# Two-layer transformer with retention, window attention, memory attention and MLPs

A Trainium2 kernel in Tile, and a series of changes to it. Each change is traced through the code, then its result is given.

The kernel keeps the activations `xs` in SBUF with features on partitions and runs four phases: layer A, an MLP, layer B and a second MLP. Projections split each fp32 operand into a high and a low F32R part and sum three TensorE products in PSUM, while the vector, scalar and GpSimd engines evacuate, normalise and split. In layer B, `run` steps Python generators in the order of the letters of `ORDER_B`, and that fixes the order in which instructions are traced and in which dependencies are seen. Tiles come from tagged pools with a fixed number of slots, PSUM from the eight banks in `BANKS`, and all semaphores are generated from the traced reads and writes. `side_by_side` adds edges that fix the order in which TensorE takes matmuls on the two 64-row halves.

## The inputs

The reference program's inputs, by name, type and shape:

~~~text
x_prompt: float32 [1, 512, 1024]
x_sample: float32 [8, 1, 1024]
cache_mem_k: float32 [2, 8, 256, 4, 64]
cache_mem_v: float32 [2, 8, 256, 4, 64]
state_ret: float32 [1, 8, 6, 128, 128]
cache_swa_k: float32 [8, 128, 4, 64]
cache_swa_v: float32 [8, 128, 4, 64]
mem_prompt: float32 [1, 256, 1024]
norm_mix: float32 [2, 1024]
w_in_a: float32 [1, 1024, 3328]
w_out_a: float32 [1, 1024, 1024]
w_in_b: float32 [1, 1024, 1024]
w_out_b: float32 [1, 1024, 1024]
attn_sinks: float32 [1, 12]
norm_mem: float32 [2, 1024]
w_mem_kv: float32 [2, 1024, 512]
norm_kv: float32 [1024]
w_kv: float32 [1024, 512]
norm_mlp: float32 [2, 1024]
w_up: float32 [2, 1024, 4096]
w_down: float32 [2, 4096, 1024]
norm_final: float32 [1024]
~~~

## The kernel

This version passes the check below. Parts that the changes do not touch are left out, as marked.

~~~python
import itertools
import math
from contextlib import ExitStack, contextmanager
from functools import partial
import numpy as np
import concourse.bacc as bacc
import concourse.bass as bass
import concourse.tile as tile
from concourse import mybir
from concourse.bass_utils import run_bass_kernel_spmd
F32 = mybir.dt.float32
F32R = mybir.dt.float32r
I32 = mybir.dt.int32
AF = mybir.ActivationFunctionType
ALU = mybir.AluOpType
AX = mybir.AxisListType
P = 128
D = 1024
KT = D // P
T = 512
NB = 8
TT = T + NB
HALVES = (slice(0, T // 2), slice(T // 2, TT))
EVEN = TT // 2
MEM = 256
RH = 6
NCH = T // P
SH = 12
FFG = 4
FK = 8
UK = KT // 2
EPS = 1e-6
NEG = -1e30
DK = P ** -0.5
SCALE = 64 ** -0.5
RS = -8192.0
ROLE_7 = ('mm', 'mm', 'ws')
BUFS_F = dict(blk=2, u=5, t=5, ws=2)
ROLE_D = ('wt', 'ot')
ORDER_F = "uddudduddudd"
ENG_UL = "vvvvvvvv"
ENG_T = "vvvp"
ENG_L = "vvpppvp"
ENG_R = dict(a='ppppvppv', m='pppppppv', f='pppppppv', b='vvvvvpvv', y='vppppppv')
ENG_B = "pvvvvvvv"
ENG_W = "pvppppvp"
BUFS_W = dict(wr=3, wh=3, wl=3)
BUFS_A = dict(blk=2, qkv=6, wp=2, mp=4, wpT=3, qw=1, kvs=1, ld=5)
BANKS = dict(mm=3, ws=2, wt=2, ot=1)
ORDER_A = "mhhhmhhhshkkhshkhshshkkkakhaakghhaghhhggghg"
ROLE_W = "mm"
BUFS_B = dict(blk=2, wp=3, mp=4, wpT=6, ld=5)
TAIL_P = (3, 5, 7)
STORES = ((1, 3, 5, 7), (0, 2, 4, 7))
KEEP = 4
POOL_W = (1, 4, 5)
POOL_N = (0, 1)
ORDER_B = "kasakkskasqqsaqwqwqwwqWwWWwWooSSSoSowWWowoWWoo"
def alibi_slopes(n):
    def pow2(m):
        start = 2.0 ** (-8.0 / m)
        return [start ** (i + 1) for i in range(m)]
    if math.log2(n).is_integer():
        s = pow2(n)
    else:
        c = 2 ** int(math.floor(math.log2(n)))
        s = pow2(c) + pow2(2 * c)[0::2][: n - c]
    return np.asarray(s, np.float32)
SLOPES = alibi_slopes(SH)
LOG_G = np.log1p(-(2.0 ** (-5.0 - np.arange(RH)))).astype(np.float32)
G1 = [float(x) for x in np.exp(LOG_G)]
GC = [float(x) for x in np.exp(np.float32(P) * LOG_G)]
def head_of(blk, half):
    return 6 * (blk // 3) + 3 * half + blk % 3
GAINS = ("mix0", "mix1", "mem0", "mem1", "kv", "mlp0", "mlp1", "final")
def constants():
# ... lines 77 to 83 left out
    for j in range(4):
        for h in range(SH):
            sb[32 * j + h] = -SLOPES[h] * (P - np.arange(P + 1, dtype=np.float32))
    for b in range(NB):
        msk[b, b // 4, 32 * (b % 4):32 * (b % 4) + 32] = 1.0
    groups = {
        "c": {"ident": np.eye(P), "ones": np.ones((P, 1))},
        "ca": {"decay": (dec * DK).transpose(1, 0, 2), "wq": np.broadcast_to(wq[None], (P, RH, P)),
               "wk": np.exp((P - 1.0 - idx)[:, None] * LOG_G[None, :]) * DK},
# ... lines 93 to 95 left out
CONSTS = constants()
def build(tc, d, o):
    nc = tc.nc
    with ExitStack() as ctx:
        pool = lambda name, bufs, **kw: ctx.enter_context(tc.tile_pool(name=name, bufs=bufs, **kw))
# ... lines 101 to 109 left out
        def phase(name, **tags):
            with tc.tile_pool(name=name, bufs=1) as w:
                now["w"], now["tags"] = w, tags
                yield
        def ps(name, role):
            return pp.tile([P, 512], F32, name=name, tag=role, bufs=banks[role])
        def half(name, dt=F32, shape=None):
            return hp.tile(shape or [P, 4, TT], dt, name=name, tag="half")
        def blk(name, shape=None, tag="blk", dt=F32):
            return now["w"].tile(shape or [P, TT], dt, name=name, tag=tag, bufs=now["tags"][tag])
        def ld(name, shape):
            return blk(name, shape, "ld")
        def engine(choice, i, turn=0):
            return nc.gpsimd if choice[len(choice) // 2 * (turn % 2) + i] == "p" else nc.vector
        def small(name, shape, tag=None):
            return sp.tile(shape, F32, name=name, tag=tag or name)
        f = lambda ap: ap.bitcast(F32)
        v2 = lambda ap: ap.rearrange("p (a b) -> p a b", a=2)
        class Pair:
            def __init__(self, name):
                self.name, self.t = name, {}
            def _at(self, part, kt):
                k = part, kt // 4
                if k not in self.t:
                    self.t[k] = half(f"{self.name}{part}{kt // 4}", F32R)
                return self.t[k][:, kt % 4, :]
            def hi(self, kt, sl=slice(0, TT), rows=slice(0, P)):
                return self._at("h", kt)[rows, sl]
            def lo(self, kt, sl=slice(0, TT), rows=slice(0, P)):
                return self._at("l", kt)[rows, sl]
            def put(self, kt, src, sl=slice(0, TT), rows=slice(0, P), eng=nc.vector):
                nc.scalar.copy(out=self.hi(kt, sl, rows), in_=src)
                eng.tensor_sub(out=self.lo(kt, sl, rows), in0=src, in1=f(self.hi(kt, sl, rows)))
        gains = cp.tile([P, len(GAINS), KT], F32, name="gains")
        sinks = cp.tile([P, SH + 1], F32, name="sinks")
        xs = cp.tile([P, KT, TT], F32, name="xs")
        x = [xs[:, kt, :] for kt in range(KT)]
        nc.sync.dma_start(out=gains, in_=d["gains"])
        def const(group, get):
            n = sum(a.shape[1] for a in CONSTS[group].values())
            t = get([P, n], F32, name=group)
            nc.sync.dma_start(out=t, in_=d[group])
            out, i = [], 0
            for a in CONSTS[group].values():
                out.append(t[:, i:i + a.shape[1]])
                i += a.shape[1]
            return out
        ident, ones = const("c", cp.tile)
        def gain(name, kt):
            return gains[:, GAINS.index(name), kt:kt + 1]
        def chunk(src, n, name, place=None, eng=nc.vector, by=None):
            raw = wp.tile([P, n], F32, name=f"{name}r", tag="wr", bufs=BUFS_W["wr"])
            wh, wl = place or (wp.tile([P, n], F32R, name=f"{name}{i}", tag=f"w{i}", bufs=BUFS_W[f"w{i}"]) for i in "hl")
            def fill(s=slice(0, n)):
                nc.sync.dma_start(out=raw[:, s], in_=src[:, s])
                if by:
                    w = raw.rearrange("p (k c) -> p k c", k=KT)
                    nc.gpsimd.tensor_tensor(out=w, in0=w, in1=gains[:, GAINS.index(by), :].unsqueeze(2).to_broadcast([P, KT, n // KT]),
                                            op=ALU.mult)
                nc.scalar.copy(out=wh[:, s], in_=raw[:, s])
                eng.tensor_sub(out=wl[:, s], in0=raw[:, s], in1=f(wh[:, s]))
            return (wh, wl), fill
        def weights(*args, **kw):
            w, fill = chunk(*args, **kw)
            fill()
            return w
        def part(name, s, role="mm"):
            return ps(f"{name}{s}", role)[:, :HALVES[s].stop - HALVES[s].start]
        def product(t, w, act, b, s, order, nb, k):
            wh, wl = w
            for kt in order:
                ws = slice((b * len(k) + kt) * P, (b * len(k) + kt + 1) * P)
                for m, (w, a) in enumerate(((wh, act.hi), (wh, act.lo), (wl, act.hi))):
                    nc.tensor.matmul(t, w[:, ws], a(kt, HALVES[s]), start=kt == k[0] and m == 0, stop=kt == k[-1] and m == 2)
        def project(src, act, name, order=range(KT), nb=1, by=None):
            w = weights(src, len(order) * nb * P, name, by=by)
            for b in range(nb):
                for s, ts in enumerate(HALVES):
                    t = part(f"{name}{b}", s)
                    product(t, w, act, b, s, order, nb, order)
                    yield b, ts, t
        def split(a, kt, g):
            nc.scalar.mul(out=a.hi(kt), in_=x[kt], mul=gain(g, kt))
            nc.vector.scalar_tensor_tensor(
                out=a.lo(kt), in0=x[kt], scalar=gain(g, kt), in1=f(a.hi(kt)), op0=ALU.mult, op1=ALU.subtract)
        def cut(op, j, src, eng):
            h, l = op[:, 0, j, :], op[:, 1, j, :]
            nc.scalar.copy(out=h, in_=src)
            eng.tensor_sub(out=l, in0=src, in1=f(h))
        def operands(name, g, scale):
            op, first = {}, {}
            left, right = slice(0, EVEN), slice(EVEN, TT)
            def combine(i, j, x0, x1, alu):
                t = blk(f"{name}t{i}{j}", [P, EVEN], "t")
                engine(ENG_T, (5, 7, 6, 4).index(i)).tensor_tensor(out=t, in0=x0, in1=x1, op=alu)
                put(i, j, t)
                return t
            def put(i, j, src):
                if i not in op:
                    op[i] = half(f"{name}{i}", F32R, [P, 2, UK, EVEN])
                cut(op[i], j, src, engine(ENG_L, i - 1))
# ... lines 211 to 226 left out
        def times(t, w, op, more=False):
            nj = op.shape[2]
            for j in range(nj):
                c = slice(j * P, j * P + P)
                for m, (i, a) in enumerate(((0, 0), (0, 1), (1, 0))):
                    nc.tensor.matmul(t, w[i][:, c], op[:, a, j, :], start=not more and j == 0 and m == 0,
                                     stop=j == nj - 1 and m == 2, skip_group_check=more)
        def seven(src, op, u, name, turn):
            n = UK * P
            raw = [wp.tile([P, KT * P], F32, name=f"{name}r{i}", tag="wr", bufs=BUFS_W["wr"]) for i in range(2)]
# ... lines 237 to 240 left out
            def parts(ids, t):
                h, l = (wp.tile([P, KT * P], F32R, name=f"{name}{i}{ids[0]}", tag=f"w{i}", bufs=BUFS_W[f"w{i}"]) for i in "hl")
                c = slice(0, len(ids) * n)
                nc.scalar.copy(out=h[:, c], in_=t)
                engine(ENG_UL, (1, 5, 3, 4).index(ids[0]), turn).tensor_sub(out=l[:, c], in0=t, in1=f(h[:, c]))
                for i, k in enumerate(ids):
                    ws[k] = h[:, i * n:i * n + n], l[:, i * n:i * n + n]
            def total(i, x0, x1, alu):
                engine(ENG_W, i, turn).tensor_tensor(out=s[i], in0=x0, in1=x1, op=alu)
# ... lines 250 to 292 left out
        class Rms:
            def __init__(self, n, cw, name, tag, direct=False):
                self.n, self.cw, self.name, self.tag, self.direct = n, cw, name, tag, direct
                self.sums = [blk(f"{name}acc", [P, n], tag)]
            def add(self, kt, src):
                acc = self.sums[0]
                sq = acc if kt == 0 else blk(f"{self.name}sq{kt}", [P, self.n], self.tag)
                nc.scalar.square(out=sq, in_=src)
                if kt == KT - 1 and self.direct:
                    self.sums.append(sq)
                elif kt:
                    engine(ENG_R[self.name[0]], 0 if self.direct else kt).tensor_add(out=acc, in0=acc, in1=sq)
            def finish(self, before=None):
# ... lines 306 to 319 left out
                r = rp.tile([P, n], F32, name=f"{name}r", tag="rms")
# ... lines 321 to 329 left out
        def rms(name, tag="blk"):
            m = Rms(TT, TT // 5, name, tag)
            for kt in range(KT):
                m.add(kt, x[kt])
            return m
        def evac(out, ts, t, r, scale=1.0):
            nc.vector.scalar_tensor_tensor(out=out[:, ts], in0=t, scalar=scale, in1=r[:, ts], op0=ALU.mult, op1=ALU.mult)
        def normed(m, jobs):
            y, r = m.finish()
            for out, scale in jobs:
                nc.vector.scalar_tensor_tensor(out=out, in0=out, scalar=scale, in1=r, op0=ALU.mult, op1=ALU.mult)
            now["norm"] = y, r
            return r
        def first(m, jobs, scale=1.0, by=None):
            for src, act, name, out in jobs:
                for _, ts, t in project(src, act, name, by=by):
                    nc.scalar.copy(out=out[:, ts], in_=t)
            return normed(m, [(j[-1], scale) for j in jobs])
        def residual(mb, ts, t):
            nc.vector.tensor_add(out=x[mb][:, ts], in0=t, in1=x[mb][:, ts])
        memkv, memx, ca, cb = {}, {}, {}, {}
        def mem_load():
            t = half("memx", shape=[P, KT, MEM])
            nc.sync.dma_start(out=t, in_=d["memT"])
            memx["x"] = [t[:, kt, :] for kt in range(KT)]
        def mem_rms():
            m = Rms(MEM, P, "mem", "qkv")
            for kt in range(KT):
                m.add(kt, memx["x"][kt])
            rt, r = m.finish()
            memx["rt"] = now["w"].tile([P, 2], F32, name="mem_rt")
            memx["r"] = now["w"].tile([P, MEM], F32, name="mem_r")
            nc.vector.tensor_scalar(out=memx["rt"], in0=rt, scalar1=1.0 / RS, scalar2=None, op0=ALU.mult)
            nc.vector.tensor_copy(out=memx["r"], in_=r)
        def mem_kv(l):
            mh = half(f"mh{l}", F32R, [P, KT, MEM])
            ml = half(f"ml{l}", F32R, [P, KT, MEM])
            for kt in range(KT):
                if kt == KT // 2:
                    yield
                g, m = gain(f"mem{l}", kt), memx["x"][kt]
                nc.scalar.mul(out=mh[:, kt, :], in_=m, mul=g)
                nc.vector.scalar_tensor_tensor(
                    out=ml[:, kt, :], in0=m, scalar=g, in1=f(mh[:, kt, :]), op0=ALU.mult, op1=ALU.subtract)
            keep = cp if l else now["w"]
            kT = keep.tile([P, 2, MEM], F32, name=f"memk{l}")
            v = keep.tile([P, 2, MEM], F32, name=f"memv{l}")
            for mb in range(2):
                wh, wl = weights(d["w_mem_kv"][l, mb], KT * P, f"wmk{l}{mb}")
                t = ps(f"memk{l}{mb}", "mm")[:, :MEM]
                for kt in range(KT):
                    ws = slice(kt * P, kt * P + P)
                    for m, (w, a) in enumerate(((wh, mh), (wh, ml), (wl, mh))):
                        nc.tensor.matmul(t, w[:, ws], a[:, kt, :], start=kt == 0 and m == 0, stop=kt == KT - 1 and m == 2)
                nc.vector.tensor_mul(out=kT[:, mb, :], in0=t, in1=memx["r"])
                yield
            t = [ps(f"memv{l}{s}", "mm")[:, :MEM] for s in range(2)]
            for i in range(2):
                wh, wl = weights(d["w_mem_kv"][l, 2 + i], KT * P, f"wmv{l}{i}")
                for s in range(2):
                    ms = slice(s * P, s * P + P)
                    for n in range(KT // 2):
                        kt, ws = KT // 2 * i + n, slice(n * MEM, n * MEM + MEM)
                        for m, (a, w) in enumerate(((mh, wh), (ml, wh), (mh, wl))):
                            nc.tensor.matmul(t[s], a[:, kt, ms], w[:, ws], start=kt == 0 and m == 0, stop=kt == KT - 1 and m == 2)
            for s in range(2):
                nc.scalar.mul(out=v[:, s, :], in_=t[s], mul=memx["rt"][:, s:s + 1])
            nc.gpsimd.dma_start(out=o["mem_k"][l], in_=kT)
            nc.gpsimd.dma_start(out=o["mem_v"][l], in_=v)
            memkv[l] = (kT, v)
            yield
        def side_by_side(*pairs):
            last = None
            for pair in pairs:
                for m in reversed(pair):
                    i = m()
                    if last is not None:
                        tc.add_manual_dep(i.ins, last.ins.name, mybir.DependencyInfo(
                            mybir.DependencyClass.NoSync, mybir.DependencyReason.DATA), reason="side by side")
                    last = i
        def mem_attention(l, qm, out):
            kT, v = memkv[l]
            rows = [slice(0, 64), slice(64, P)]
            for bl in range(2):
                p = {}
                for qp in range(2):
                    s = [ps(f"ms{l}{bl}{hh}{qp}", "ws").rearrange("p (b m) -> p b m", b=2) for hh in range(2)]
                    side_by_side(*([partial(nc.tensor.matmul, s[hh][:, b, :], qm[bl][r, (2 * qp + b) * P:(2 * qp + b + 1) * P], kT[r, bl, :],
                                            start=True, stop=True) for hh, r in enumerate(rows)] for b in range(2)))
                    for hh in range(2):
                        t = p[hh, qp] = blk(f"p{l}{bl}{hh}{qp}", [P, 2, MEM], "mp")
                        nm, sm, ri = (small(n, [P, 2]) for n in ("nm", "sm", "ri"))
                        nc.vector.tensor_reduce(out=nm, in_=s[hh], axis=AX.X, op=ALU.max, negate=True)
                        for b in range(2):
                            nc.scalar.activation(out=t[:, b, :], in_=s[hh][:, b, :], func=AF.Exp,
                                                 bias=nm[:, b:b + 1], accum_out=sm[:, b:b + 1])
                        nc.vector.reciprocal(out=ri, in_=sm)
                        for b in range(2):
                            nc.vector.tensor_scalar(out=t[:, b, :], in0=t[:, b, :], scalar1=ri[:, b:b + 1], scalar2=None, op0=ALU.mult)
                yield
                pv = ps(f"mo{l}{bl}", "ot")
                for mh in range(2):
                    pT = []
                    for hh in range(2):
                        t = ps(f"mt{l}{bl}{hh}{mh}", "wt")
                        for qb in range(NCH):
                            nc.tensor.transpose(t[:, qb * P:qb * P + P], p[hh, qb // 2][:, qb % 2, mh * P:mh * P + P], ident)
                        pT.append(blk(f"mpT{l}{bl}{hh}{mh}", [P, T], "wpT"))
                        (nc.scalar.copy if hh else nc.vector.tensor_copy)(out=pT[hh], in_=t)
                    side_by_side([partial(nc.tensor.matmul, pv[r, :], v[:, mh, (2 * bl + hh) * 64:(2 * bl + hh) * 64 + 64], pT[hh],
                                          start=mh == 0, stop=mh == 1) for hh, r in enumerate(rows)])
                out.put(6 + bl, pv, slice(0, T))
                yield
        def mem_sample(l, qm, out):
            qdm = now["w"].tile([P, 2, NB, 32], F32, name="qdm")
            nc.gpsimd.memset(qdm, 0.0)
            for bl in range(2):
                for hh in range(2):
                    r = slice(64 * hh, 64 * hh + 64)
                    nc.vector.tensor_copy(out=qdm[r, bl, :, 2 * bl + hh], in_=qm[bl][r, T:TT])
            for g in range(2):
                s = ps(f"ss{l}{g}", "ws")[:, 0:MEM]
                for j in range(4):
                    kc = ld(f"kc{l}{g}{j}", [P, 2, MEM])
                    nc.sync.dma_start(out=kc, in_=d["mem_k"][l, :, 4 * g + j])
                    for bl in range(2):
                        nc.tensor.matmul(s[32 * j:32 * j + 32, :], qdm[:, bl, 4 * g + j, :], kc[:, bl, :],
                                         start=bl == 0, stop=bl == 1, tile_position=(0, 32 * j))
                p = blk(f"sp{l}{g}", [P, MEM], "wp")
                nm, sm, ri = (small(n, [P, 1]) for n in ("snm", "ssm", "sri"))
                nc.vector.tensor_reduce(out=nm, in_=s, axis=AX.X, op=ALU.max, negate=True)
                nc.scalar.activation(out=p, in_=s, func=AF.Exp, bias=nm, accum_out=sm)
                nc.vector.reciprocal(out=ri, in_=sm)
                nc.vector.tensor_scalar(out=p, in0=p, scalar1=ri, scalar2=None, op0=ALU.mult)
                yield
                t = ps(f"st{l}{g}", "wt")[:, 0:MEM]
                for mh in range(2):
                    nc.tensor.transpose(t[:, mh * P:mh * P + P], p[:, mh * P:mh * P + P], ident)
                pT = blk(f"spT{l}{g}", [P, 2, P], "wpT")
                nc.vector.tensor_copy(out=pT.rearrange("p a b -> p (a b)"), in_=t)
                ov = ps(f"sv{l}{g}", "ot")[:, 0:MEM]
                for j in range(4):
                    vc = ld(f"vc{l}{g}{j}", [P, 2, MEM])
                    nc.sync.dma_start(out=vc, in_=d["mem_v"][l, :, 4 * g + j])
                    for mh in range(2):
                        nc.tensor.matmul(ov[32 * j:32 * j + 32, :], pT[:, mh, 32 * j:32 * j + 32], vc[:, mh, :],
                                         start=mh == 0, stop=mh == 1, tile_position=(0, 32 * j))
                osb = blk(f"so{l}{g}", [P, MEM], "wp")
                nc.scalar.copy(out=osb, in_=ov)
                tv = ps(f"sx{l}{g}", "wt")[:, 0:MEM].rearrange("p (l j c) -> p l j c", l=2, j=4)
                for bl in range(2):
                    nc.tensor.transpose(tv[:, bl], osb[:, bl * P:bl * P + P], ident)
                res = small("mres", [P, 2, 4])
                for bl in range(2):
                    for hh in range(2):
                        r = slice(64 * hh, 64 * hh + 64)
                        nc.vector.tensor_copy(out=res[r, bl, :], in_=tv[r, bl, :, 2 * bl + hh])
                for bl in range(2):
                    out.put(6 + bl, res[:, bl, :], slice(T + 4 * g, T + 4 * g + 4))
                yield
        def retention(h, q, k, v, out):
# ... lines 491 to 514 left out
            S = blk(f"S{h}", [P, NCH, P], "wpT")
# ... lines 516 to 523 left out
            for g in range(2):
# ... lines 525 to 532 left out
                nc.vector.tensor_tensor(out=kv, in0=t, in1=ks[:, gs].unsqueeze(2).to_broadcast([P, 4, P]), op=ALU.mult)
                nc.vector.scalar_tensor_tensor(out=s0[g], in0=s0[g], scalar=G1[h], in1=kv, op0=ALU.mult, op1=ALU.add)
                nc.gpsimd.dma_start(out=o["ret_s"][:, h, gs], in_=s0[g])
            NG = NCH + 2
            to, ts = ps(f"ro{h}", "ot"), ps(f"rp{h}", "ws")
            for n in range(NCH):
                nc.tensor.matmul(to[:, n * P:n * P + P], st[:, n, :], vtok[:, n, :], start=True, stop=n == 0)
                if n:
                    nc.tensor.matmul(to[:, n * P:n * P + P], qw[:, n - 1, :], S[:, n - 1, :], start=False, stop=True)
            for b in range(NB):
                j, g = b % 4, b // 4
                nc.tensor.matmul(ts[32 * j:32 * j + 32, g * P:g * P + P], q[:, T + b:T + b + 1].to_broadcast([P, 32]),
                                 s0[g][:, j, :], start=True, stop=True, tile_position=(0, 32 * j))
            sl = lambda n: to[:, n * P:n * P + P] if n < NCH else ts[:, (n - NCH) * P:(n - NCH) * P + P]
            bs = small("bs", [P, NG, 6])
            mv = small("mv", [P, NG, 2])
            for n in range(NG):
                nc.vector.bn_stats(out=bs[:, n, :], in_=sl(n))
                nc.vector.bn_aggr(out=mv[:, n, :], in_=bs[:, n, :])
            a, y = (small(f"gn{i}", [P, NG]) for i in "ay")
            nc.vector.tensor_scalar(out=a, in0=mv[:, :, 1], scalar1=EPS, scalar2=None, op0=ALU.add)
            rsqrt(y, a)
            nc.vector.tensor_scalar(out=y, in0=y, scalar1=1.0 / RS, scalar2=None, op0=ALU.mult)
            on = blk(f"on{h}", [P, NCH, P], "wp"), blk(f"op{h}", [P, 2, P], "kvs")
            for n in range(NG):
                nc.vector.tensor_scalar(out=on[n // NCH][:, n % NCH, :], in0=sl(n), scalar1=mv[:, n, 0:1], scalar2=y[:, n:n + 1],
                                        op0=ALU.subtract, op1=ALU.mult)
            tx, ty = ps(f"rx{h}", "wt"), ps(f"ry{h}", "wt")
            for n in range(NG):
                nc.tensor.transpose((tx if n < NCH else ty)[:, (n % NCH) * P:(n % NCH) * P + P], on[n // NCH][:, n % NCH, :], ident)
            nc.scalar.copy(out=out[:, 0:T], in_=tx)
            nc.vector.tensor_copy(out=out[:, T:TT].rearrange("p (g j) -> p g j", g=2),
                                  in_=ty[:, 0:2 * P].rearrange("p (g j c) -> p g j c", g=2, j=4)[:, :, :, 0])
        def win_pair(kb, q, kT, vt, out, role):
            rows = [slice(0, 64), slice(64, P)]
            for qb in range(NCH):
                qs = slice(qb * P, qb * P + P)
                k0 = 0 if qb else P
                ks = slice((qb - 1) * P + k0, qb * P + P)
                kbs = range(k0 // P, 2)
                ot = ps(f"wo{kb}{qb}", "ot")
                s = [[ps(f"ws{kb}{qb}{hh}{i}", role if i else "ws").rearrange("p (b m) -> p b m", b=2) for i in range(2)]
                     for hh in range(2)]
                sv = [[s[hh][i // 2][:, i % 2, k0:] for i in range(3)] for hh in range(2)]
                side_by_side(*([partial(nc.tensor.matmul, sv[hh][i], q[3 * kb + i][r, qs], kT[r, ks], start=True, stop=True)
                                for hh, r in enumerate(rows)] for i in range(3)))
                p = blk(f"wp{kb}{qb}", [P, 6, 2 * P], "wp")
                pv = p[:, :, k0:]
                for j in range(6):
                    nc.vector.scalar_tensor_tensor(out=pv[:, j, :], in0=cb["nd"][:, k0:], scalar=float(SLOPES[6 * kb + j]),
                                                   in1=sv[j // 3][j % 3], op0=ALU.mult, op1=ALU.add)
                m, nm, sm, es = (small(f"w{i}", [P, 6]) for i in ("m", "nm", "sm", "es"))
                sk = sinks[:, 6 * kb:6 * kb + 6]
                nc.vector.tensor_reduce(out=m, in_=pv, axis=AX.X, op=ALU.max)
                nc.vector.tensor_max(out=m, in0=m, in1=sk)
                nc.vector.tensor_scalar(out=nm, in0=m, scalar1=-1.0, scalar2=None, op0=ALU.mult)
                nc.vector.tensor_sub(out=es, in0=sk, in1=m)
                nc.scalar.activation(out=es, in_=es, func=AF.Exp)
                for j in range(6):
                    nc.scalar.activation(out=pv[:, j, :], in_=pv[:, j, :], func=AF.Exp, bias=nm[:, j:j + 1],
                                         accum_out=sm[:, j:j + 1])
                nc.vector.tensor_add(out=sm, in0=sm, in1=es)
                nc.vector.reciprocal(out=sm, in_=sm)
                for j in range(6):
                    (nc.gpsimd if j % 3 in POOL_N else nc.vector).tensor_scalar(
                        out=pv[:, j, :], in0=pv[:, j, :], scalar1=sm[:, j:j + 1], scalar2=1.0, op0=ALU.mult, op1=ALU.mult)
                yield
                for kk in kbs:
                    pT = []
                    for hh in range(2):
                        t = ps(f"wt{kb}{qb}{hh}{kk}", "wt")
                        for i in range(3):
                            nc.tensor.transpose(t[:, i * P:i * P + P], p[:, 3 * hh + i, kk * P:kk * P + P], ident)
                        pT.append(blk(f"wpT{kb}{qb}{hh}{kk}", [P, 3 * P], "wpT"))
                        nc.scalar.copy(out=pT[hh], in_=t[:, 0:3 * P])
                    side_by_side([partial(nc.tensor.matmul, ot[r, 0:3 * P], vt[:, qb - 1 + kk, (2 * kb + hh) * 64:(2 * kb + hh) * 64 + 64],
                                          pT[hh], start=kk == k0 // P, stop=kk == 1) for hh, r in enumerate(rows)])
                for i in range(3):
                    out.put(3 * kb + i, ot[:, i * P:i * P + P], qs)
                yield
        def win_sample(q, kT, vs, out):
            for i in range(6):
                for hh in range(2):
                    r = slice(64 * hh, 64 * hh + 64)
                    nc.vector.tensor_copy(out=cb["qdw"][r, i // 3, :, head_of(i, hh)], in_=q[i][r, T:TT])
            tn = ps("wsn", "wt")[0:NB, 0:MEM]
            for i in range(2):
                nc.tensor.transpose(tn[:, i * P:i * P + P], vs[:, i, :], ident)
            vn = small("wvn", [NB, MEM])
            nc.vector.tensor_copy(out=vn, in_=tn)
            nc.gpsimd.dma_start(out=o["swa_vs"][P - 1], in_=vn)
            for g in range(2):
                s = ps(f"wss{g}", "ws")[:, 0:P + 1]
                for j2 in range(2):
                    b0 = 4 * g + 2 * j2
                    kc = ld(f"kwc{g}{j2}", [P, 2, 2, P + 1])
                    nc.sync.dma_start(out=kc[:, :, :, 0:P], in_=d["swa_k"][:, :, b0:b0 + 2])
                    for kb in range(2):
                        nc.vector.tensor_copy(out=kc[:, kb, :, P], in_=kT[kb][:, T + b0:T + b0 + 2])
                    nc.gpsimd.dma_start(out=o["swa_ks"][:, :, b0:b0 + 2], in_=kc[:, :, :, 1:P + 1])
                    for j in range(2 * j2, 2 * j2 + 2):
                        for kb in range(2):
                            nc.tensor.matmul(s[32 * j:32 * j + 32, :], cb["qdw"][:, kb, 4 * g + j, :], kc[:, kb, j % 2, :],
                                             start=kb == 0, stop=kb == 1, tile_position=(0, 32 * j))
                p = blk(f"wsp{g}", [P, P + 1], "wp")
                nc.vector.tensor_add(out=p, in0=s, in1=cb["sbias"])
                m, nm, sm, es = (small(f"ws{i}", [P, 1]) for i in ("m", "nm", "sm", "es"))
                sk = sinks[:, SH:SH + 1]
                nc.vector.tensor_reduce(out=m, in_=p, axis=AX.X, op=ALU.max)
                nc.vector.tensor_max(out=m, in0=m, in1=sk)
                nc.vector.tensor_scalar(out=nm, in0=m, scalar1=-1.0, scalar2=None, op0=ALU.mult)
# ... lines 644 to 679 left out
        def mlp(l, last):
# ... lines 681 to 684 left out
            def up(g, hid):
                for n in range(0, FK, 2):
                    u = [blk(f"u{l}{g}{n}{i}", tag="u") for i in range(2)]
                    seven([d["w_up"][l, g * FK + n + i] for i in range(2)], op, u, f"u{l}{g}{n}", n // 2)
                    if not r:
                        r.append(m.finish(before)[1])
                    for i in range(2):
                        nc.vector.scalar_tensor_tensor(out=u[i], in0=u[i], scalar=0.0, in1=r[0], op0=ALU.max, op1=ALU.mult)
                        nc.scalar.square(out=u[i], in_=u[i])
                        hid.put(n + i, u[i])
                    yield
            def down(g, hid):
                for mb in range(KT):
                    w = weights(d["w_down"][l, g, mb], FK * P, f"d{l}{g}{mb}")
                    for s, ts in enumerate(HALVES):
                        t = part(f"d{l}{g}{mb}", s, ROLE_D[s])
                        product(t, w, hid, 0, s, range(FK), 1, range(FK))
                        residual(mb, ts, t)
                    yield
# ... lines 704 to 722 left out
            high = now["w"].tile([P, 4, 4, TT], F32R, name=f"hid{l}")
            def room(g):
                hid = Pair(f"hid{l}{g}")
                if g % 2:
                    hid.t.update({(part, i): high[:, 2 * j + i] for j, part in enumerate("hl") for i in range(2)})
                return hid
# ... lines 729 to 735 left out
            else:
                for _ in down(FFG - 1, hids[FFG - 1]):
                    pass
        def run(order, **work):
            for w in order:
                next(work[w], None)
            for w in work.values():
                for _ in w:
                    pass
        def layer_a():
# ... lines 746 to 776 left out
            def heads():
                for h in range(RH):
                    qkv = [blk(f"{s}{h}", tag="qkv") for s in "qkv"]
                    for i in range(3):
                        for _, ts, t in project(d["w_in_a"][2 + 3 * h + i], a, f"qkv{h}{i}"):
                            evac(qkv[i], ts, t, r)
                        if i < 2:
                            yield
                    retention(h, *qkv, oret[h])
                    yield
            def gate(h):
                gt = blk(f"gt{h}")
                for _, ts, t in project(d["w_in_a"][20 + h], a, f"ga{h}"):
                    evac(gt, ts, t, r, 0.5)
                th = blk(f"th{h}")
                nc.scalar.activation(out=th, in_=gt, func=AF.Tanh)
                nc.vector.scalar_tensor_tensor(out=gt, in0=th, scalar=1.0, in1=gt, op0=ALU.add, op1=ALU.mult)
                nc.vector.tensor_mul(out=gt, in0=gt, in1=oret[h])
                out.put(h, gt)
            def memory():
                mem_load()
                yield
                mem_rms()
                yield
            run(ORDER_A, h=heads(), g=(gate(h) for h in range(RH)), m=memory(), k=(step for l in range(2) for step in mem_kv(l)),
                s=mem_sample(0, qm, out), a=mem_attention(0, qm, out))
            for mb in range(KT):
                for _, ts, t in project(d["w_out_a"][mb], out, f"oa{mb}", [6, 7, 0, 1, 2, 3, 4, 5]):
                    residual(mb, ts, t)
        def layer_b():
            b = Pair("b")
            for kt in range(KT):
                b.put(kt, x[kt], eng=engine(ENG_B, kt))
            m = rms("b", "wp")
            r = None
            sb = now["w"].tile
            cb["qdw"] = sb([P, 2, NB, 32], F32, name="qdw")
            nc.gpsimd.memset(cb["qdw"], 0.0)
            cb["nd"], cb["sbias"], msk = const("cb", sb)
            cb["msk"] = msk.rearrange("p (g q) -> p g q", g=2)
            qb_ = [half(f"qb{i}") for i in range(2)]
            q = [qb_[i // 4][:, i % 4, :] for i in range(8)]
            qm = q[6:8]
            kvb = half("kvb", shape=[P, 4 * TT])
            kT = [kvb[:, i * TT:(i + 1) * TT] for i in range(2)]
            vt = kvb[:, 2 * TT:2 * TT + NCH * MEM].rearrange("p (n e) -> p n e", n=NCH)
            vT = [blk(f"vT{i}") for i in range(2)]
            vs = small("vs", [P, 2, NB])
            out = Pair("ob")
            def project_kv(i):
                for _, ts, t in project(d["w_kv"][i], b, f"kv{i}", by="kv"):
                    evac((kT + vT)[i], ts, t, r)
                if i == 1:
                    nc.gpsimd.dma_start(out=o["swa_kp"],
                                        in_=kvb[:, 0:2 * TT].rearrange("p (i t) -> p i t", i=2)[:, :, T - P:T])
                if i == 3:
                    for n in range(2):
                        t = ps(f"vtokp{n}", "wt")
                        for m in range(2):
                            for i in range(2):
                                nc.tensor.transpose(t[:, m * MEM + i * P:m * MEM + i * P + P],
                                                    vT[i][:, (2 * n + m) * P:(2 * n + m + 1) * P], ident)
                        nc.scalar.copy(out=vt[:, 2 * n:2 * n + 2, :].rearrange("p b e -> p (b e)"), in_=t)
                    nc.gpsimd.dma_start(out=o["swa_vp"], in_=vt[:, NCH - 1, :])
                    for i in range(2):
                        nc.vector.tensor_copy(out=vs[:, i, :], in_=vT[i][:, T:TT])
            def project_q(i):
                for _, ts, t in project(d["w_in_b"][i], b, f"qb{i}", by="mix1"):
                    evac(q[i], ts, t, r, SCALE)
            r = first(m, [(d["w_in_b"][6 + i], b, f"qb{6 + i}", qm[i]) for i in range(2)], SCALE, "mix1")
            src = lambda mb: (d["w_out_b"][mb], KT * P, f"ob{mb}")
            order = [6, 7, 0, 1, 2, 3, 4, 5]
            ahead = []
            def project_out(mb, s):
                if s == 0:
                    t = half(f"obw{mb}", F32R, [P, 2, KT * P]) if mb < KEEP else None
                    ahead.append(weights(*src(mb), t if t is None else [t[:, 0], t[:, 1]], nc.gpsimd if mb in POOL_W else nc.vector))
                t = part(f"ob{mb}", s)
                product(t, ahead[mb], out, 0, s, order, 1, order)
                residual(mb, HALVES[s], t)
            run(ORDER_B, k=(project_kv(i) for i in range(4)), q=(project_q(i) for i in range(6)),
                w=win_pair(0, q, kT[0], vt, out, ROLE_W), W=win_pair(1, q, kT[1], vt, out, ROLE_W),
                s=mem_sample(1, qm, out), S=win_sample(q, kT, vs, out), a=mem_attention(1, qm, out),
                o=(project_out(mb, 0) for mb in range(KEEP + 3)))
            for mb in range(KEEP + 3):
                project_out(mb, 1)
            for mb in range(KEEP + 3, KT):
                for _, ts, t in project(d["w_out_b"][mb], out, f"ob{mb}", order):
                    residual(mb, ts, t)
        def final(m, s, ts):
            r = m.finish()[1]
            for kt in range(KT):
                y = x[kt][:, ts]
                (nc.vector if s and kt not in TAIL_P else nc.gpsimd).tensor_mul(out=y, in0=y, in1=r)
                if kt in STORES[s]:
                    k = slice(max((i for i in STORES[s] if i < kt), default=-1) + 1, kt + 1)
                    nc.sync.dma_start(out=o["yT"][:, k, ts], in_=xs[:, k, ts])
                yield
        with phase("A", **BUFS_A):
            layer_a()
        with phase("FA", **BUFS_F):
            mlp(0, False)
        with phase("B", **BUFS_B):
            layer_b()
        with phase("FB", **BUFS_F):
            mlp(1, True)
OUTS = {
    "yT": (P, KT, TT), "ret_p": (P, RH, P), "ret_s": (P, RH, NB, P), "swa_kp": (P, 2, P), "swa_vp": (P, MEM),
    "swa_ks": (P, 2, NB, P), "swa_vs": (P, NB, MEM), "mem_k": (2, P, 2, MEM), "mem_v": (2, P, 2, MEM),
}
def _fm(a):
    return a.T.reshape(-1, P, a.shape[0]).transpose(1, 0, 2)
def _tiles(w, n=P):
    k, m = w.shape
    return w.reshape(k // P, P, m // n, n).transpose(2, 1, 0, 3).reshape(m // n, P, -1)
def kernel(**inputs):
# ... lines 893 to 925 left out
    for n, a in arrays.items():
        feed[f"in_{n}"] = np.ascontiguousarray(a)
        d[n] = nc.dram_tensor(f"in_{n}", a.shape, F32, kind="ExternalInput").ap()
    for n, s in OUTS.items():
        o[n] = nc.dram_tensor(f"out_{n}", s, F32, kind="ExternalOutput").ap()
# ... lines 931 to 948 left out
~~~

## The check

Each version is built for the chip and then run in the instruction-level simulator with its race detector on. The run must end, and the outputs must be finite and agree with the reference within bounds. A version can fail by a data race (a PSUM bank conflict among them), a semaphore race, a deadlock, NaN or inf, wrong values, a read of memory that it has not written, or a refusal by the build. The simulator fills memory that was never written with NaN and refuses most reads of bytes that still belong to an earlier tile. Tile gives a tile its slot at its first write; tiles of one tag take their slots in the order in which the code first writes them, while other ready work may be reordered; a deadlock over slots is found when the kernel is built.

## Change 1, to the kernel above

~~~diff
--- before.py
+++ after.py
@@ -568,45 +568,46 @@
             for qb in range(NCH):
                 qs = slice(qb * P, qb * P + P)
                 k0 = 0 if qb else P
+                nk = 2 * P - k0
                 ks = slice((qb - 1) * P + k0, qb * P + P)
-                kbs = range(k0 // P, 2)
                 ot = ps(f"wo{kb}{qb}", "ot")
-                s = [[ps(f"ws{kb}{qb}{hh}{i}", role if i else "ws").rearrange("p (b m) -> p b m", b=2) for i in range(2)]
-                     for hh in range(2)]
-                sv = [[s[hh][i // 2][:, i % 2, k0:] for i in range(3)] for hh in range(2)]
-                side_by_side(*([partial(nc.tensor.matmul, sv[hh][i], q[3 * kb + i][r, qs], kT[r, ks], start=True, stop=True)
-                                for hh, r in enumerate(rows)] for i in range(3)))
-                p = blk(f"wp{kb}{qb}", [P, 6, 2 * P], "wp")
-                pv = p[:, :, k0:]
-                for j in range(6):
-                    nc.vector.scalar_tensor_tensor(out=pv[:, j, :], in0=cb["nd"][:, k0:], scalar=float(SLOPES[6 * kb + j]),
-                                                   in1=sv[j // 3][j % 3], op0=ALU.mult, op1=ALU.add)
-                m, nm, sm, es = (small(f"w{i}", [P, 6]) for i in ("m", "nm", "sm", "es"))
-                sk = sinks[:, 6 * kb:6 * kb + 6]
-                nc.vector.tensor_reduce(out=m, in_=pv, axis=AX.X, op=ALU.max)
-                nc.vector.tensor_max(out=m, in0=m, in1=sk)
-                nc.vector.tensor_scalar(out=nm, in0=m, scalar1=-1.0, scalar2=None, op0=ALU.mult)
-                nc.vector.tensor_sub(out=es, in0=sk, in1=m)
-                nc.scalar.activation(out=es, in_=es, func=AF.Exp)
-                for j in range(6):
-                    nc.scalar.activation(out=pv[:, j, :], in_=pv[:, j, :], func=AF.Exp, bias=nm[:, j:j + 1],
-                                         accum_out=sm[:, j:j + 1])
-                nc.vector.tensor_add(out=sm, in0=sm, in1=es)
-                nc.vector.reciprocal(out=sm, in_=sm)
-                for j in range(6):
-                    (nc.gpsimd if j % 3 in POOL_N else nc.vector).tensor_scalar(
-                        out=pv[:, j, :], in0=pv[:, j, :], scalar1=sm[:, j:j + 1], scalar2=1.0, op0=ALU.mult, op1=ALU.mult)
-                yield
-                for kk in kbs:
-                    pT = []
-                    for hh in range(2):
-                        t = ps(f"wt{kb}{qb}{hh}{kk}", "wt")
+                for hh in range(2):
+                    r = slice(64 * hh, 64 * hh + 64)
+                    g = 2 * kb + hh
+                    s = [ps(f"ws{g}{qb}{i}", role if i else "ws").rearrange("p (b m) -> p b m", b=2) for i in range(2)]
+                    sv = [s[i // 2][:, i % 2, k0:] for i in range(3)]
+                    for i in range(3):
+                        nc.tensor.matmul(sv[i], q[3 * kb + i][r, qs], kT[r, ks], start=True, stop=True)
+                    p = blk(f"wp{g}{qb}", [P, 3, 2 * P], "wp")
+                    pv = p[:, :, k0:]
+                    hq = 6 * kb + 3 * hh
+                    for i in range(3):
+                        nc.vector.scalar_tensor_tensor(out=pv[:, i, :], in0=cb["nd"][:, k0:], scalar=float(SLOPES[hq + i]),
+                                                       in1=sv[i], op0=ALU.mult, op1=ALU.add)
+                    m, nm, sm, es = (small(f"w{i}", [P, 3]) for i in ("m", "nm", "sm", "es"))
+                    sk = sinks[:, hq:hq + 3]
+                    nc.vector.tensor_reduce(out=m, in_=pv, axis=AX.X, op=ALU.max)
+                    nc.vector.tensor_max(out=m, in0=m, in1=sk)
+                    nc.vector.tensor_scalar(out=nm, in0=m, scalar1=-1.0, scalar2=None, op0=ALU.mult)
+                    nc.vector.tensor_sub(out=es, in0=sk, in1=m)
+                    nc.scalar.activation(out=es, in_=es, func=AF.Exp)
+                    for i in range(3):
+                        nc.scalar.activation(out=pv[:, i, :], in_=pv[:, i, :], func=AF.Exp, bias=nm[:, i:i + 1],
+                                             accum_out=sm[:, i:i + 1])
+                    nc.vector.tensor_add(out=sm, in0=sm, in1=es)
+                    nc.vector.reciprocal(out=sm, in_=sm)
+                    for i in range(3):
+                        (nc.gpsimd if i in POOL_N else nc.vector).tensor_scalar(out=pv[:, i, :], in0=pv[:, i, :], scalar1=sm[:, i:i + 1], scalar2=1.0,
+                                                op0=ALU.mult, op1=ALU.mult)
+                    kbs = range(k0 // P, 2)
+                    for kk in kbs:
+                        t = ps(f"wt{g}{qb}{kk}", "wt")
                         for i in range(3):
-                            nc.tensor.transpose(t[:, i * P:i * P + P], p[:, 3 * hh + i, kk * P:kk * P + P], ident)
-                        pT.append(blk(f"wpT{kb}{qb}{hh}{kk}", [P, 3 * P], "wpT"))
-                        nc.scalar.copy(out=pT[hh], in_=t[:, 0:3 * P])
-                    side_by_side([partial(nc.tensor.matmul, ot[r, 0:3 * P], vt[:, qb - 1 + kk, (2 * kb + hh) * 64:(2 * kb + hh) * 64 + 64],
-                                          pT[hh], start=kk == k0 // P, stop=kk == 1) for hh, r in enumerate(rows)])
+                            nc.tensor.transpose(t[:, i * P:i * P + P], p[:, i, kk * P:kk * P + P], ident)
+                        pT = blk(f"wpT{g}{qb}{kk}", [P, 3 * P], "wpT")
+                        nc.scalar.copy(out=pT, in_=t[:, 0:3 * P])
+                        nc.tensor.matmul(ot[r, 0:3 * P], vt[:, qb - 1 + kk, g * 64:g * 64 + 64],
+                                         pT, start=kk == k0 // P, stop=kk == 1)
                 for i in range(3):
                     out.put(3 * kb + i, ot[:, i * P:i * P + P], qs)
                 yield
~~~

The change makes `win_pair` treat the two 64-row halves one after the other, with three-head score and `p` tiles, and yield once per query block. Two things are to be checked: whether the halves' accumulation groups in the shared `ot` bank leave each other's partial sums intact, and whether `ORDER_B`, with fewer steps per `win_pair`, still has `q`, `kT`, `vt` and `out` written before they are read.

`ot` is one [P, 512] tile per query block. Half 0 accumulates into `ot[r, 0:3 * P]` on partitions 0 to 63 and half 1 on partitions 64 to 127, each opened by `start=kk == k0 // P`. The Trainium skill's PSUM page says that such a start clears written-bits only in the 32-partition quadrants the matmul writes. Half 0 covers quadrants 0 and 1, half 1 covers 2 and 3, so neither start touches the other's sums. Each half also has its own score tiles, and a bank passes to a later tile only after the `scalar_tensor_tensor` readers.

In `ORDER_B` four `k` and three `q` precede the first `w`, giving `kT`, all of `vt` and `q[0]` to `q[2]`. Six `q` precede the first `W`. Before the first `o` stand six `w` and four `W`. Each generator now has four steps, each putting 128 columns, and surplus `next(work[w], None)` calls do nothing. All 512 columns of blocks 0 to 5 are put, and four `a` steps put blocks 6 and 7. Columns from 512 on are read only after `run` has emptied every generator.

Verdict: it passes the check.

Result: the version passed the check.

## Change 2, to the kernel above

~~~diff
--- before.py
+++ after.py
@@ -54,8 +54,8 @@
 STORES = ((1, 3, 5, 7), (0, 2, 4, 7))
 KEEP = 4
 POOL_W = (1, 4, 5)
-POOL_N = (0, 1)
-ORDER_B = "kasakkskasqqsaqwqwqwwqWwWWwWooSSSoSowWWowoWWoo"
+ACT_N = (2, 5)
+ORDER_B = "kaksqaqsqwakwswkwaqwswqwWqWSwWoSWoSWoSWoWoWooW"
 def alibi_slopes(n):
     def pow2(m):
         start = 2.0 ** (-8.0 / m)
@@ -571,9 +571,8 @@
                 ks = slice((qb - 1) * P + k0, qb * P + P)
                 kbs = range(k0 // P, 2)
                 ot = ps(f"wo{kb}{qb}", "ot")
-                s = [[ps(f"ws{kb}{qb}{hh}{i}", role if i else "ws").rearrange("p (b m) -> p b m", b=2) for i in range(2)]
-                     for hh in range(2)]
-                sv = [[s[hh][i // 2][:, i % 2, k0:] for i in range(3)] for hh in range(2)]
+                s = [ps(f"ws{kb}{qb}{i}", role if i == 2 else "ws").rearrange("p (b m) -> p b m", b=2) for i in range(3)]
+                sv = [[s[i][:, n, k0:] for i, n in at] for at in (((1, 0), (0, 1), (2, 1)), ((0, 0), (2, 0), (1, 1)))]
                 side_by_side(*([partial(nc.tensor.matmul, sv[hh][i], q[3 * kb + i][r, qs], kT[r, ks], start=True, stop=True)
                                 for hh, r in enumerate(rows)] for i in range(3)))
                 p = blk(f"wp{kb}{qb}", [P, 6, 2 * P], "wp")
@@ -594,8 +593,10 @@
                 nc.vector.tensor_add(out=sm, in0=sm, in1=es)
                 nc.vector.reciprocal(out=sm, in_=sm)
                 for j in range(6):
-                    (nc.gpsimd if j % 3 in POOL_N else nc.vector).tensor_scalar(
-                        out=pv[:, j, :], in0=pv[:, j, :], scalar1=sm[:, j:j + 1], scalar2=1.0, op0=ALU.mult, op1=ALU.mult)
+                    if j in ACT_N:
+                        nc.scalar.mul(out=pv[:, j, :], in_=pv[:, j, :], mul=sm[:, j:j + 1])
+                    else:
+                        nc.vector.tensor_scalar(out=pv[:, j, :], in0=pv[:, j, :], scalar1=sm[:, j:j + 1], scalar2=None, op0=ALU.mult)
                 yield
                 for kk in kbs:
                     pT = []
@@ -824,22 +825,21 @@
             vs = small("vs", [P, 2, NB])
             out = Pair("ob")
             def project_kv(i):
+                dst = kT[i] if i < 2 else vT[i - 2]
                 for _, ts, t in project(d["w_kv"][i], b, f"kv{i}", by="kv"):
-                    evac((kT + vT)[i], ts, t, r)
+                    evac(dst, ts, t, r)
                 if i == 1:
                     nc.gpsimd.dma_start(out=o["swa_kp"],
                                         in_=kvb[:, 0:2 * TT].rearrange("p (i t) -> p i t", i=2)[:, :, T - P:T])
+                if i > 1:
+                    t = ps(f"vtokp{i}", "wt")
+                    for n in range(NCH):
+                        nc.tensor.transpose(t[:, n * P:n * P + P], dst[:, n * P:n * P + P], ident)
+                    e = (i - 2) * P
+                    nc.scalar.copy(out=vt[:, :, e:e + P], in_=t.rearrange("p (n e) -> p n e", n=NCH))
+                    nc.vector.tensor_copy(out=vs[:, i - 2, :], in_=dst[:, T:TT])
                 if i == 3:
-                    for n in range(2):
-                        t = ps(f"vtokp{n}", "wt")
-                        for m in range(2):
-                            for i in range(2):
-                                nc.tensor.transpose(t[:, m * MEM + i * P:m * MEM + i * P + P],
-                                                    vT[i][:, (2 * n + m) * P:(2 * n + m + 1) * P], ident)
-                        nc.scalar.copy(out=vt[:, 2 * n:2 * n + 2, :].rearrange("p b e -> p (b e)"), in_=t)
                     nc.gpsimd.dma_start(out=o["swa_vp"], in_=vt[:, NCH - 1, :])
-                    for i in range(2):
-                        nc.vector.tensor_copy(out=vs[:, i, :], in_=vT[i][:, T:TT])
             def project_q(i):
                 for _, ts, t in project(d["w_in_b"][i], b, f"qb{i}", by="mix1"):
                     evac(q[i], ts, t, r, SCALE)
@@ -854,7 +854,7 @@
                 t = part(f"ob{mb}", s)
                 product(t, ahead[mb], out, 0, s, order, 1, order)
                 residual(mb, HALVES[s], t)
-            run(ORDER_B, k=(project_kv(i) for i in range(4)), q=(project_q(i) for i in range(6)),
+            run(ORDER_B, k=(project_kv(i) for i in (0, 2, 1, 3)), q=(project_q(i) for i in range(6)),
                 w=win_pair(0, q, kT[0], vt, out, ROLE_W), W=win_pair(1, q, kT[1], vt, out, ROLE_W),
                 s=mem_sample(1, qm, out), S=win_sample(q, kT, vs, out), a=mem_attention(1, qm, out),
                 o=(project_out(mb, 0) for mb in range(KEEP + 3)))
~~~

The change packs `win_pair` scores into three PSUM tiles, moves normalisation from GpSimd to the vector and scalar engines, transposes each value block in its own `project_kv` step, and reorders layer B's steps. Two things are to be checked: whether both `win_pair` generators have put columns 0 to 255 of `out` before the first `project_out`, and whether score matmuls that overlap across row halves write different banks of `s`.

Before the first `o` the string has eight `w` and three `W`. The fourth `W` puts query block 1, and it comes after the first `o`, so columns 128 to 255 of blocks 3 to 5 are not yet put when `project_out(0, 0)` reads them. The same product also reads blocks 0 to 2, which come from scores that `w` computes much earlier. The scores are met first.

`side_by_side` takes each pair reversed, so with the new `sv` TensorE receives six matmuls on rows 64, 0, 64, 0, 64, 0. They write `s[0]`, `s[1]`, `s[2]` and then `s[0]`, `s[1]`, `s[2]` again. The first and the fourth share the bank of `s[0]`: rows 64 to 127 into its first half, rows 0 to 63 into its second, 128 columns each in block 0, on all partitions.

Both run on TensorE, and the edges between them are `NoSync`, which place no semaphore wait. The Trainium skill's PSUM page says that different row tiles writing one bank and quadrant collide unless software synchronises them. The first step of `w` already races.

Verdict: it fails with a data race.

Result: the version failed with a data race.

~~~text
PsumBankConflict: PSUM bank conflict (core 0): PE WRITE(ws000_8435) and the earlier PE WRITE(ws000_8435) both use PSUM bank 4, partitions 0-31, and nothing orders them: the earlier instruction is PE instruction #5513 and engine PE is only synchronized with PE instructions through #5470. PSUM collision: two Tensor Engine matmuls from different row tiles (stationary operands at SBUF partitions 64 and 0, tiling mode 64x128) write the same PSUM bank quadrant (partitions 0-127 and 0-127) without ordering. The PE array runs different row tiles of one tiling mode concurrently; on trn2 this is NRT error 1004 (PSUM_COLLISION) at 4 or more fp32 columns per matmul and silently wrong sums at 1-2 columns. Order the two with a semaphore wait, or put them on different banks. (neuron-cc's scheduler fences such pairs, in a pass concourse does not run; Tile serializes the accesses to each PSUM bank.)
[cut]
~~~

## Change 3, to the kernel above

~~~diff
--- before.py
+++ after.py
@@ -54,8 +54,8 @@
 STORES = ((1, 3, 5, 7), (0, 2, 4, 7))
 KEEP = 4
 POOL_W = (1, 4, 5)
-POOL_N = (0, 1)
-ORDER_B = "kasakkskasqqsaqwqwqwwqWwWWwWooSSSoSowWWowoWWoo"
+ACT_N = (2, 5)
+ORDER_B = "kaksqaqsqwakwswkwaqwswqwqWwWSWSWoWoSWoSWoWooo"
 def alibi_slopes(n):
     def pow2(m):
         start = 2.0 ** (-8.0 / m)
@@ -594,8 +594,10 @@
                 nc.vector.tensor_add(out=sm, in0=sm, in1=es)
                 nc.vector.reciprocal(out=sm, in_=sm)
                 for j in range(6):
-                    (nc.gpsimd if j % 3 in POOL_N else nc.vector).tensor_scalar(
-                        out=pv[:, j, :], in0=pv[:, j, :], scalar1=sm[:, j:j + 1], scalar2=1.0, op0=ALU.mult, op1=ALU.mult)
+                    if j in ACT_N:
+                        nc.scalar.mul(out=pv[:, j, :], in_=pv[:, j, :], mul=sm[:, j:j + 1])
+                    else:
+                        nc.vector.tensor_scalar(out=pv[:, j, :], in0=pv[:, j, :], scalar1=sm[:, j:j + 1], scalar2=None, op0=ALU.mult)
                 yield
                 for kk in kbs:
                     pT = []
@@ -824,22 +826,21 @@
             vs = small("vs", [P, 2, NB])
             out = Pair("ob")
             def project_kv(i):
+                dst = kT[i] if i < 2 else vT[i - 2]
                 for _, ts, t in project(d["w_kv"][i], b, f"kv{i}", by="kv"):
-                    evac((kT + vT)[i], ts, t, r)
+                    evac(dst, ts, t, r)
                 if i == 1:
                     nc.gpsimd.dma_start(out=o["swa_kp"],
                                         in_=kvb[:, 0:2 * TT].rearrange("p (i t) -> p i t", i=2)[:, :, T - P:T])
+                if i > 1:
+                    t = ps(f"vtokp{i}", "wt")
+                    for n in range(NCH):
+                        nc.tensor.transpose(t[:, n * P:n * P + P], dst[:, n * P:n * P + P], ident)
+                    e = (i - 2) * P
+                    nc.scalar.copy(out=vt[:, :, e:e + P], in_=t.rearrange("p (n e) -> p n e", n=NCH))
+                    nc.vector.tensor_copy(out=vs[:, i - 2, :], in_=dst[:, T:TT])
                 if i == 3:
-                    for n in range(2):
-                        t = ps(f"vtokp{n}", "wt")
-                        for m in range(2):
-                            for i in range(2):
-                                nc.tensor.transpose(t[:, m * MEM + i * P:m * MEM + i * P + P],
-                                                    vT[i][:, (2 * n + m) * P:(2 * n + m + 1) * P], ident)
-                        nc.scalar.copy(out=vt[:, 2 * n:2 * n + 2, :].rearrange("p b e -> p (b e)"), in_=t)
                     nc.gpsimd.dma_start(out=o["swa_vp"], in_=vt[:, NCH - 1, :])
-                    for i in range(2):
-                        nc.vector.tensor_copy(out=vs[:, i, :], in_=vT[i][:, T:TT])
             def project_q(i):
                 for _, ts, t in project(d["w_in_b"][i], b, f"qb{i}", by="mix1"):
                     evac(q[i], ts, t, r, SCALE)
@@ -854,7 +855,7 @@
                 t = part(f"ob{mb}", s)
                 product(t, ahead[mb], out, 0, s, order, 1, order)
                 residual(mb, HALVES[s], t)
-            run(ORDER_B, k=(project_kv(i) for i in range(4)), q=(project_q(i) for i in range(6)),
+            run(ORDER_B, k=(project_kv(i) for i in (0, 2, 1, 3)), q=(project_q(i) for i in range(6)),
                 w=win_pair(0, q, kT[0], vt, out, ROLE_W), W=win_pair(1, q, kT[1], vt, out, ROLE_W),
                 s=mem_sample(1, qm, out), S=win_sample(q, kT, vs, out), a=mem_attention(1, qm, out),
                 o=(project_out(mb, 0) for mb in range(KEEP + 3)))
~~~

The change moves `win_pair` normalisation from GpSimd to the vector and scalar engines, transposes each value block in its own `project_kv` step, runs those steps as 0, 2, 1, 3, and rewrites `ORDER_B`. Two things are to be checked: whether `w` and `W` have put columns 0 to 255 of `out` before the first `project_out`, and whether each `kT[kb]` and `vt` column block is written before the `win_pair` step reading it.

Each `win_pair` generator takes two steps per query block and puts 128 columns in the second. Before the first `o` the string has eight `w` and four `W`. So `w` has put all 512 columns of blocks 0 to 2, and `W` has put query blocks 0 and 1, columns 0 to 255 of blocks 3 to 5. Four `a` steps have put blocks 6 and 7. `project_out(mb, 0)` reads `HALVES[0]`, exactly columns 0 to 255. `project_out(mb, 1)` runs after `run` has drained everything.

The `k` steps run with `i` 0, 2, 1, 3. Two of them and three `q` precede the first `w`, so `kT[0]` and `q[0]` to `q[2]` exist. Step `i` 2 has filled `vt[:, :, e:e + P]` with `e` 0 for all four blocks, and `w` reads only value columns 0 to 127, from its second step on. `kT[1]` and columns 128 to 255 come from the third and fourth `k`; these and the sixth `q` precede the first `W`. The stores at `i == 1` and `i == 3` follow steps 0 and 2, whose data they also read.

Verdict: it passes the check.

Result: the version passed the check.

## Change 4, on top of change 1

~~~diff
--- before.py
+++ after.py
@@ -856,7 +856,7 @@
                 product(t, ahead[mb], out, 0, s, order, 1, order)
                 residual(mb, HALVES[s], t)
             run(ORDER_B, k=(project_kv(i) for i in range(4)), q=(project_q(i) for i in range(6)),
-                w=win_pair(0, q, kT[0], vt, out, ROLE_W), W=win_pair(1, q, kT[1], vt, out, ROLE_W),
+                w=win_pair(0, q, kT[0], vt, out, "ws"), W=win_pair(1, q, kT[1], vt, out, ROLE_W),
                 s=mem_sample(1, qm, out), S=win_sample(q, kT, vs, out), a=mem_attention(1, qm, out),
                 o=(project_out(mb, 0) for mb in range(KEEP + 3)))
             for mb in range(KEEP + 3):
~~~

The change makes the first `win_pair` take its second score tile from the `ws` banks instead of `mm`, so both tiles of a half share that tag. Two things are to be checked: whether the two `ws` slots hold every score tile that one half needs live at once, and whether those slots come free for the next half, `mem_sample` and `win_sample` without waiting on work queued behind them.

One half builds `s` from two [P, 512] fp32 tiles, one 2 KiB bank each: `s[0]` takes two heads' scores and `s[1]` one. `BANKS` gives `ws` two slots. When `s[1]` is first written, `s[0]` is the only live `ws` tile of this half, so both fit. The three `scalar_tensor_tensor` calls read all three scores into `p`, and no later line of the half reads `s`.

These readers need the matmuls, `cb["nd"]` and a `wp` slot, all from earlier code. Each `p` ends at its transposes within the same step, and `ot` ends at `out.put` before the only yield, so `win_pair` holds no tile across a yield. All four `s` steps precede the first `w`, so `mem_sample` is finished by then. `W` and `win_sample` ask for one `ws` tile at a time, after `w` has traced its readers. Every slot wait thus points backwards in the code, and no circle can form. The waits also separate the row tiles: the next half's matmul enters a bank only after the vector reads that followed the earlier matmul.

Verdict: it passes the check.

Result: the version passed the check.

## Change 5, to the kernel above

~~~diff
--- before.py
+++ after.py
@@ -855,7 +855,7 @@
                 product(t, ahead[mb], out, 0, s, order, 1, order)
                 residual(mb, HALVES[s], t)
             run(ORDER_B, k=(project_kv(i) for i in range(4)), q=(project_q(i) for i in range(6)),
-                w=win_pair(0, q, kT[0], vt, out, ROLE_W), W=win_pair(1, q, kT[1], vt, out, ROLE_W),
+                w=win_pair(0, q, kT[0], vt, out, "ws"), W=win_pair(1, q, kT[1], vt, out, ROLE_W),
                 s=mem_sample(1, qm, out), S=win_sample(q, kT, vs, out), a=mem_attention(1, qm, out),
                 o=(project_out(mb, 0) for mb in range(KEEP + 3)))
             for mb in range(KEEP + 3):
~~~

The change makes the first `win_pair` take all four score tiles of a query block from the `ws` tag, which has two banks, instead of two from `ws` and two from `mm`. Two things are to be checked: whether the readers of `s[0][0]` and `s[1][0]` can finish before `s[0][1]` and `s[1][1]` are first written, and whether the matmul order fixed by `side_by_side` forms no cycle with those slot waits.

`side_by_side` first writes `s[1][0]`, then `s[0][0]`, which fill the two `ws` banks. The pair for `i` 1 goes into the second halves of these same tiles. Only the pair for `i` 2 opens `s[1][1]` and `s[0][1]`. The readers of the first two tiles are the `scalar_tensor_tensor` calls with `j` 0, 1, 3 and 4. They need the first four matmuls, `cb["nd"]` and one `wp` slot for `p`. Each writes its own slice `pv[:, j, :]`, so none depends on `j` 2 or 5. They are ready while the last pair waits, may be scheduled ahead of it, and free both banks.

The chain from `side_by_side` runs forward through six matmuls, with the `i` 2 pair last. That pair waits for the four readers, and of these six matmuls the readers wait only for the four before it. `j` 2 and `j` 5 then follow the last pair. No edge leads back, so there is no cycle. Within a pair the halves hold different banks, and a reused bank is entered only after vector reads that followed its earlier matmuls.

Verdict: it passes the check.

Result: the version passed the check.
